# A change to a kernel

A Trainium2 kernel in Tile. Each change is traced through the code before it is run; then its result is given, and at the end why.

## The inputs

From the reference program:

~~~python
D_MODEL = 1024
BATCH = 1
SEQ = 256
DEPTH = 2
HEAD_DIM = 64
QBLK = 128
SPARSE_QCHUNK = 32
NEG_INF = -1e30
EPS = 1e-6
NSA_HEADS = 4
CMP_BLOCK = 32
CMP_STRIDE = 16
CMP_HIDDEN = 256
SEL_BLOCK = 64
SEL_TOPK = 8
NSA_WINDOW = 512
FORCE_BONUS = 1e4
SWA_HEADS = 4
SWA_KV_HEADS = 2
SWA_WINDOW = 128
MOBA_HEADS = 4
MOBA_BLOCK = 256
MOBA_TOPK = 3
MLA_HEADS = 4
MLA_Q_RANK = 384
MLA_KV_RANK = 128
MLA_NOPE = 64
MLA_ROPE = 32
MLA_V = 64
ROPE_THETA = 10000.0
N_BRANCH = 4
BRANCH_WIDTH = 256
N_GROUPS = 4
EXPERTS_PER_GROUP = 8
N_EXPERTS = N_GROUPS * EXPERTS_PER_GROUP
TOPK_IN_GROUP = 2
D_EXPERT = 256
MOE_BLOCK = 128
QK_NSA_Q = 0
QK_NSA_KC = 1
QK_NSA_KS = 2
QK_NSA_KW = 3
QK_SWA_Q = 4
QK_SWA_K = 5
QK_MOBA_Q = 6
QK_MOBA_K = 7
QK_MLA_Q = 8
QK_MLA_K = 9
N_QK = 10
D_IN = sum(IN_SIZES)
kernel_name = 'hybrid_nsa_swa_moba_mla_hmoe_trunk'
_drawn_inputs = setup_inputs
def setup_inputs(seed: int = 0) -> dict:
    key = jax.random.key(seed)
    ks = jax.random.split(key, 24)
    f32 = jnp.float32
    L = DEPTH
    D = D_MODEL
    def nrm(k, shape, fan_in, s=1.0):
        return (s * fan_in ** -0.5) * jax.random.normal(k, shape, f32)
    def gain(k, shape):
        return 1.0 + 0.05 * jax.random.normal(k, shape, f32)
    return {
        'x': jax.random.normal(ks[0], (BATCH, SEQ, D), f32),
        'c': jax.random.normal(ks[1], (BATCH, D), f32),
        'w_ada': nrm(ks[2], (L, D, 6 * D), D, 0.5),
        'b_ada': 0.02 * jax.random.normal(ks[3], (L, 6 * D), f32),
        'norm_gain': gain(ks[4], (L, 2, D)),
        'w_in': nrm(ks[5], (L, D, D_IN), D),
        'qk_gain': gain(ks[6], (L, N_QK, HEAD_DIM)),
        'cmp_pe': 0.02 * jax.random.normal(ks[7], (L, 2, CMP_BLOCK, HEAD_DIM), f32),
        'cmp_w1': nrm(ks[8], (L, 2, CMP_BLOCK * HEAD_DIM, CMP_HIDDEN), CMP_BLOCK * HEAD_DIM),
        'cmp_w2': nrm(ks[9], (L, 2, CMP_HIDDEN, HEAD_DIM), CMP_HIDDEN),
        'swa_sinks': jax.random.normal(ks[10], (L, SWA_HEADS), f32),
        'lat_gain_q': gain(ks[11], (L, MLA_Q_RANK)),
        'lat_gain_kv': gain(ks[12], (L, MLA_KV_RANK)),
        'rope_gain': gain(ks[13], (L, 2, MLA_ROPE)),
        'w_uq': nrm(ks[14], (L, MLA_Q_RANK, MLA_HEADS * (MLA_NOPE + MLA_ROPE)), MLA_Q_RANK),
        'w_ukv': nrm(ks[15], (L, MLA_KV_RANK, MLA_HEADS * (MLA_NOPE + MLA_V)), MLA_KV_RANK),
        'w_branch': nrm(ks[16], (L, N_BRANCH, BRANCH_WIDTH, D), BRANCH_WIDTH),
        'w_out': nrm(ks[17], (L, D, D), D),
        'w_coarse': nrm(ks[18], (L, D, N_GROUPS), D),
        'b_coarse': 0.01 * jax.random.normal(ks[19], (L, N_GROUPS), f32),
        'w_fine': nrm(ks[20], (L, D, N_EXPERTS), D),
        'b_fine': 0.01 * jax.random.normal(ks[21], (L, N_EXPERTS), f32),
        'w13': nrm(ks[22], (L, N_EXPERTS, D, 2 * D_EXPERT), D),
        'w2': nrm(ks[23], (L, N_EXPERTS, D_EXPERT, D), D_EXPERT),
    }
def setup_inputs(seed=0):
    import zlib
    import numpy as np
    out = dict(_drawn_inputs(seed))
    spreads = {}
    factors = {'qk_gain': 5.55,
     'cmp_pe': 8.0,
     'swa_sinks': 14.029,
     'lat_gain_q': 8.0,
     'lat_gain_kv': 6.852,
     'rope_gain': 7.624,
     'b_coarse': 7.047,
     'b_fine': 8.0}
    for name, (base, spread) in spreads.items():
        noise = np.random.default_rng([zlib.crc32(name.encode()), seed]).standard_normal(out[name].shape)
        drawn = base * np.exp(spread * noise) if base else spread * noise
        out[name] = jnp.asarray(drawn.astype(out[name].dtype))
    for name, factor in factors.items():
        out[name] = (out[name] * factor).astype(out[name].dtype)
    return out
~~~

## The kernel

This version passes the check below. Parts that the changes do not touch are left out, as marked.

~~~python
import math
from contextlib import ExitStack
import concourse.bass as bass
import concourse.tile as tile
from concourse import mybir
from concourse.bass import ds
from concourse._compat import with_exitstack
FT = mybir.dt.float32
FR = mybir.dt.float32r
I32 = mybir.dt.int32
U32 = mybir.dt.uint32
AF = mybir.ActivationFunctionType
OP = mybir.AluOpType
AX = mybir.AxisListType
S, D, DEPTH = 256, 1024, 2
KT = D // 128
EPS = 1e-6
NE, DE = 32, 256
CAP = 64
# ... lines 20 to 22 left out
CH = [(0, 512), (512, 396), (908, 512), (1420, 512), (1932, 384), (2316, 160)]
GATE0 = 2476
C_ID, C_DM, C_DW, C_MK, C_CM, C_VIS, C_COS, C_SIN, C_TRI, C_IOTA, C_EI, C_N = (
# ... lines 26 to 58 left out
def kernel_body(ctx, tc, x_in, c_in, w_ada, b_ada, norm_gain, w_in, qk_gain, cmp_pe, cmp_w1, cmp_w2,
# ... lines 60 to 62 left out
    V, A, G, T = nc.vector, nc.scalar, nc.gpsimd, nc.tensor
    SL = _slopes()
    cst = ctx.enter_context(tc.tile_pool(name="cst", bufs=1))
# ... lines 66 to 68 left out
    def dap(t, off, ap):
        return bass.AP(tensor=t.tensor, offset=t.offset + off, ap=ap)
    TAGS = {"q4": 8, "qk": 5, "VA": 1, "VB": 1, "VC": 1, "big8": 2, "o": 2, "oT": 2, "ws": 4, "hh": 1, "hl": 1,
            "gt": 4, "sm": 24, "smb": 6, "wr": 1, "cw2": 1, "G1": 1, "G2": 1}
    def T_(tag, shape, dt=FT):
        return sb.tile(shape, dt, name=tag, tag=tag, bufs=TAGS[tag])
    def at(shape, dt=FT):
        return ps.tile(shape, dt, name="at", tag="at", bufs=4)
    def mmb():
        return ps.tile([128, 512], FT, name="mm", tag="mm", bufs=4)
    plan, tiles, free = [], {}, {"ring": NRING, "q4": 0}
    nxt = [0]
    def unit(key, *dmas, tag="ring"):
        plan.append((key, dmas, tag))
    def advance():
        while nxt[0] < len(plan):
            key, dmas, tag = plan[nxt[0]]
# ... lines 86 to 88 left out
            if tag == "ring":
                t = sb.tile([128, 2048], FT, name="ring", tag="ring", bufs=NRING)
# ... lines 91 to 95 left out
            tiles[key] = t
            nxt[0] += 1
    def done(key):
        tiles.pop(key)
        free["q4" if key[0] == "w2" else "ring"] += 1
        advance()
    DIN = w_in.shape[2]
    def plan_key(key):
# ... lines 104 to 110 stand in the diff
            unit(key, (0, 4 * n, n, dap(w_in, (l * D + hf * 512) * DIN + c0,
                                        [[DIN, 128], [128 * DIN, 4], [1, n]])))
        elif kind == "cmp":
            _, _, i, hf = key
            unit(key, (0, 2048, 256, dap(cmp_w1, ((l * 2 + i) * 2048 + hf * 1024) * 256,
                                         [[256, 128], [128 * 256, 8], [1, 256]])))
        elif kind == "mla":
            unit(key, (0, 1152, 384, dap(w_uq, l * 384 * 384, [[384, 128], [128 * 384, 3], [1, 384]])),
                 (1152, 1664, None, dap(w_ukv, l * 128 * 512, [[512, 128], [1, 512]])))
        elif kind == "br":
            unit(key, (0, 2048, 1024, dap(w_branch, (l * 4 + key[2]) * 256 * D, [[D, 128], [128 * D, 2], [1, D]])))
        elif kind == "out":
            _, _, n, hf = key
            unit(key, (0, 2048, 512, dap(w_out, (l * D + hf * 512) * D + n * 512, [[D, 128], [128 * D, 4], [1, 512]])))
        elif kind == "w13":
            _, _, e, hf = key
            unit(key, (0, 2048, 512, dap(w13, ((l * NE + e) * D + hf * 512) * 512,
                                         [[512, 128], [128 * 512, 4], [1, 512]])))
        else:
            _, _, e, k = key
            unit(key, (0, 1024, None, dap(w2, ((l * NE + e) * DE + k * 128) * D, [[D, 128], [1, D]])), tag="q4")
    x = cst.tile([128, 2, D], FT, name="x")
    K = cst.tile([128, C_N], FT, name="K")
    crow = cst.tile([8, 128], FT, name="crow")
    A.dma_start(crow, dap(c_in, 0, [[128, 8], [1, 128]]))
    nc.sync.dma_start(K[:, :128], consts[:, :128])
    bada = cst.tile([12 * DEPTH, 512], FT, name="bada")
    A.dma_start(bada, dap(b_ada, 0, [[512, 12 * DEPTH], [1, 512]]))
    prow, wr, cw2 = {}, {}, {}
    def load_rows(l, eng):
        t = T_("smb", [R_N, 128])
        eng.dma_start(t[R_NORM:R_NORM + 16], dap(norm_gain, l * 2 * D, [[128, 16], [1, 128]]))
        eng.dma_start(t[R_QK:R_QK + 10].rearrange("p (a b) -> p a b", a=2),
                      dap(qk_gain, l * 640, [[64, 10], [0, 2], [1, 64]]))
        eng.dma_start(t[R_LQ:R_LQ + 3], dap(lat_gain_q, l * 384, [[128, 3], [1, 128]]))
        eng.dma_start(t[R_LKV:R_LKV + 1], dap(lat_gain_kv, l * 128, [[128, 1], [1, 128]]))
        eng.dma_start(t[R_PE:R_PE + 32], dap(cmp_pe, l * 4096, [[128, 32], [1, 128]]))
        prow[l] = t
    def load_weights(l):
        wr[l] = T_("wr", [128, KT, 40])
        G.memset(wr[l][:, :, 4:8], 0.0)
        G.dma_start(wr[l][:, :, 0:4], dap(w_coarse, l * D * 4, [[4, 128], [512, KT], [1, 4]]))
        G.dma_start(wr[l][:, :, 8:40], dap(w_fine, l * D * 32, [[32, 128], [4096, KT], [1, 32]]))
        cw2[l] = T_("cw2", [128, 2, 2, 64])
        G.dma_start(cw2[l], dap(cmp_w2, l * 2 * 256 * 64, [[64, 128], [16384, 2], [8192, 2], [1, 64]]))
    load_rows(0, A)
    rgain, sink, rb = [], [], []
    def load_rest():
        for l in range(DEPTH):
            t = cst.tile([128, 2, 32], FT, name=f"rgain{l}")
            G.dma_start(t, dap(rope_gain, l * 64, [[0, 128], [32, 2], [1, 32]]))
            rgain.append(t)
            t = cst.tile([128, 4], FT, name=f"sink{l}")
            G.dma_start(t, dap(swa_sinks, l * 4, [[0, 128], [1, 4]]))
            sink.append(t)
            t = cst.tile([128, 40], FT, name=f"rb{l}")
            G.memset(t[:, 4:8], -1e30)
            G.dma_start(t[:, 0:4], dap(b_coarse, l * 4, [[0, 128], [1, 4]]))
            G.dma_start(t[:, 8:40], dap(b_fine, l * 32, [[0, 128], [1, 32]]))
            rb.append(t)
        load_rows(1, G)
    ID = K[:, C_ID:C_ID + 128]
    one = cst.tile([128, 1], FT, name="one")
    V.memset(one, 1.0)
    ones = one.to_broadcast([128, 128])
    prm, prs, mlg, nsink = [], [], [], []
    def params(l):
        p = at([128, R_N])
        T.transpose(p, prow[l], ID[0:R_N, 0:R_N])
        t = cst.tile([128, R_N], FT, name=f"prm{l}")
        V.tensor_copy(t, p)
        prm.append(t)
        s = cst.tile([128, 10], FT, name=f"prs{l}")
        V.tensor_scalar(s, t[:, R_QK:R_QK + 10], 0.125, None, op0=OP.mult)
        prs.append(s)
        m = cst.tile([128, 2], FT, name=f"mlg{l}")
# ... lines 187 to 189 left out
        mlg.append(m)
    def sinks(l):
        n = cst.tile([128, 4], FT, name=f"nsink{l}")
        V.tensor_scalar(n, sink[l], -1.0, None, op0=OP.mult)
        nsink.append(n)
    def sm(n):
        return T_("sm", [128, n])
    def rsqrt(ss, n, inv, eng=None):
        v, y, t, u = sm(n), sm(n), sm(n), sm(n)
        E = eng or G
        E.tensor_scalar(v, ss, inv, EPS, op0=OP.mult, op1=OP.add)
        E.tensor_scalar(y.bitcast(I32), v.bitcast(I32), -0.5, float(0x5F3759DF), op0=OP.mult, op1=OP.add)
# ... lines 202 to 218 left out
    cs = cst.tile([128, KT], FT, name="cs")
    def silu_c():
        c = at([128, 8])
        T.transpose(c, crow, ID[0:8, 0:8])
        th, u = sm(8), sm(8)
        A.activation(th, c, AF.Tanh, scale=0.5)
        V.scalar_tensor_tensor(u, th, 1.0, c, op0=OP.add, op1=OP.mult)
        V.tensor_scalar(cs, u, 0.5, None, op0=OP.mult)
# ... lines 227 to 243 stand in the diff
            A.activation(st["r"], st["p"], AF.Copy)
        def cols():
# ... lines 246 to 286 stand in the diff
        j = T_("gt", [128, 512])
        A.activation(j, eng_in, AF.Square, accum_out=ss[:, 2 * n + t:2 * n + t + 1])
    def rstd_of(ss):
        s2 = sm(2)
        V.tensor_tensor(s2, ss[:, 0:2], ss[:, 2:4], op=OP.add)
        return rsqrt(s2, 2, 1.0 / D, V)
    def transpose_bank(src, q):
        p = at([128, 2, 256])
        for i in range(2):
            for t in range(2):
                kt = 2 * q + i
                T.transpose(p[:, i, 128 * t:128 * t + 128], src[:, t, 128 * kt:128 * kt + 128], ID)
        return p
    def split(hi, lo, src):
        A.activation(hi, src, AF.Copy)
        V.tensor_tensor(lo, src, hi, op=OP.subtract)
    H = {}
    def gemm_units(l, c, n, fin):
        st = {}
        def spl(k):
            w = tiles[("in", l, c, k // 4)][:, (k % 4) * n:(k % 4) * n + n]
            st[k] = T_("ws", [128, 2, 512], FR)
            split(st[k][:, 0, :n], st[k][:, 1, :n], w)
            if k % 4 == 3:
                done(("in", l, c, k // 4))
        def mm(k):
            if k == 0:
                st["p"] = [mmb(), mmb()]
            w = st.pop(k)
            hh, hl = H["hh"], H["hl"]
            for i, (a, b) in enumerate(((hh, 0), (hl, 0), (hh, 1))):
                for t in range(2):
                    T.matmul(st["p"][t][:, :n], a[:, k, 128 * t:128 * t + 128], w[:, b, :n],
                             start=k == 0 and i == 0, stop=k == KT - 1 and i == 2)
            if k == KT - 1:
                fin(st["p"])
        return [(lambda k=k: spl(k), lambda k=k: mm(k), ("in", l, c, k // 4)) for k in range(KT)]
    R, VV, GL = {}, {}, {}
    def chunk_fin(c):
        def f(p):
            def cp(dst, src):
                A.activation(dst, src, AF.Copy)
            if c < 4:
                R[c] = T_("q4", [128, 2, 512])
            for t in range(2):
# ... lines 332 to 337 left out
                elif c == 1:
# ... lines 339 to 343 left out
                    A.activation(GL["t"][:, t], q[:, 128:140], AF.Tanh, scale=0.5)
                elif c == 2:
# ... lines 346 to 350 left out
                elif c == 3:
# ... lines 352 to 355 left out
                elif c == 4:
# ... lines 357 to 366 left out
    def gate_units(l, b, h):
        st = {}
        def fin(p):
            st["t"] = []
            for t in range(2):
                g = T_("gt", [128, 512])
                A.activation(g, p[t], AF.Tanh, scale=0.5)
                st["t"].append(g)
        def proj(t):
            w = tiles[("br", l, b)]
            p = mmb()
            for k in range(2):
                T.matmul(p, OT[b][:, k, 128 * t:128 * t + 128], w[:, k * D + 512 * h:k * D + 512 * h + 512],
                         start=k == 0, stop=k == 1)
            g = st["t"][t]
            dst = H["mixed"][:, t, 512 * h:512 * h + 512]
# ... lines 383 to 391 left out
    def out_units(l):
        st = {"w": {}}
        def mixed_t(f):
            a, b = T_("q4", [128, 4, 256], FR), T_("q4", [128, 4, 256], FR)
            for q in range(2):
                p = transpose_bank(H["mixed"], 2 * f + q)
                split(a[:, 2 * q:2 * q + 2], b[:, 2 * q:2 * q + 2], p)
# ... lines 399 to 404 stand in the diff
                done(("out", l, n, f))
        def mm(f, n, k):
            if f == 0 and k == 0:
                st["acc", n] = [mmb(), mmb()]
            w = st["w"].pop((f, n, k))
            hi, lo = st["m", f]
            for j, (a, b) in enumerate(((hi, 0), (lo, 0), (hi, 1))):
                for t in range(2):
# ... lines 413 to 422 stand in the diff
                u[f] += [(lambda f=f, n=n, k=k: spl(f, n, k), lambda f=f, n=n, k=k: mm(f, n, k), ("out", l, n, f))
                         for k in range(4)]
        m = [(None, lambda f=f: mixed_t(f), None) for f in range(2)]
        return m, u
    def prep(raw, n, groups):
# ... lines 428 to 432 left out
        ss = sm(2 * n)
        V.tensor_reduce(ss.rearrange("p (t h) -> p t h", t=2), sq.rearrange("p t (h d) -> p t h d", d=64),
                        axis=AX.X, op=OP.add)
# ... lines 436 to 438 left out
        for col, heads, copies, dst in groups:
            h0 = col // 64
            for t in range(2):
                o = xn[:, t, dst:dst + 64 * heads * copies].rearrange("p (h c d) -> p h c d", c=copies, d=64)
                i = r4[:, t, h0:h0 + heads, None, :].to_broadcast([128, heads, copies, 64])
                s = y[:, t, h0:h0 + heads, None, None].to_broadcast([128, heads, copies, 64])
# ... lines 445 to 447 left out
    def pairs(xn, col, n, dst, gain):
        p = at([128, 2, 256])
        for i in range(n):
            for t in range(2):
                T.transpose(p[:, i, 128 * t:128 * t + 128], xn[:, t, col + 128 * i:col + 128 * i + 128], ID)
        V.tensor_scalar(dst, p[:, 0:n], gain, None, op0=OP.mult)
    def scores(qf, kf, j):
        p0, p1 = at([128, 2, 128]), at([128, 2, 256])
# ... lines 456 to 460 left out
    def biased(p, j, slopes, table):
# ... lines 462 to 464 left out
        if slopes is None:
            mk = tab[:, None, 0:128].to_broadcast([128, 2, 128])
# ... lines 467 to 475 left out
        m = sm(4)
        m3 = m.rearrange("p (t i) -> p t i", t=2)
        V.tensor_reduce(m3[:, 0], s[:, :, 0:128], axis=AX.X, op=OP.max, negate=True)
        V.tensor_reduce(m3[:, 1], s[:, :, 128:384], axis=AX.X, op=OP.max, negate=True)
        return s, m3
    def exps(s, m3, j, sinks):
        su = sm(4)
        su3 = su.rearrange("p (t i) -> p t i", t=2)
        es = None
        if sinks is not None:
            V.tensor_tensor(m3, m3, sinks[1][:, None, j:4:2].to_broadcast([128, 2, 2]), op=OP.min)
            es = sm(4)
            G.tensor_tensor(es.rearrange("p (t i) -> p t i", t=2), m3,
                            sinks[0][:, None, j:4:2].to_broadcast([128, 2, 2]), op=OP.add)
        for i in range(2):
            A.activation(s[:, i, 0:128], s[:, i, 0:128], AF.Exp, bias=m3[:, 0, i:i + 1], accum_out=su3[:, 0, i:i + 1])
            A.activation(s[:, i, 128:384], s[:, i, 128:384], AF.Exp, bias=m3[:, 1, i:i + 1],
# ... lines 493 to 518 left out
    def attend(qf, kf, vf, slopes, table, oall, gate=None, sinks=None, add=False):
        st = [{}, {}]
# ... lines 521 to 574 left out
    def g_nsa(l):
# ... lines 576 to 603 left out
        X = T_("q4", [128, 2, 16, 32])
# ... lines 605 to 628 left out
        A.activation(th, hid, AF.Tanh, scale=0.5)
        yield
        V.scalar_tensor_tensor(th, th, 1.0, hid, op0=OP.add, op1=OP.mult)
# ... lines 632 to 678 left out
        cm = K[:, C_CM:C_CM + 64].rearrange("p (t n) -> p t n", t=2)
# ... lines 680 to 685 left out
        V.tensor_tensor(s, s, b32(m), op=OP.subtract)
# ... lines 687 to 709 left out
        V.tensor_tensor(tmp, o2, bc(rcc), op=OP.mult)
        G.tensor_tensor(oa, oa, tmp, op=OP.add)
# ... lines 712 to 743 left out
    def g_mla(l):
# ... lines 745 to 781 left out
        for t in range(2):
            p = at([128, 384])
            for k in range(3):
                T.matmul(p, cT[:, k, 128 * t:128 * t + 128], w[:, 384 * k:384 * k + 384], start=k == 0, stop=k == 2)
            p2 = at([128, 512])
            T.matmul(p2, cT[:, 3, 128 * t:128 * t + 128], w[:, 1152:1664], start=True, stop=True)
            A.activation(q[:, t], p, AF.Copy)
            A.activation(kv[:, t], p2, AF.Copy)
# ... lines 790 to 795 left out
        ss = sm(24)
# ... lines 797 to 800 left out
        V.tensor_reduce(s3[:, 0], sq4[:, :, :, 0:64], axis=AX.X, op=OP.add)
        V.tensor_reduce(s3[:, 1], sq4[:, :, :, 64:96], axis=AX.X, op=OP.add)
# ... lines 803 to 805 left out
        V.tensor_reduce(s3[:, 2], sk, axis=AX.X, op=OP.add)
# ... lines 807 to 811 left out
        V.tensor_tensor(rot[:, :, 0:4], q4[:, :, :, 64:96], y[:, 1, :, :, None].to_broadcast([128, 2, 4, 32]),
                        op=OP.mult)
        for t in range(2):
            G.tensor_tensor(rot[:, t, 0:4], rot[:, t, 0:4], rgain[l][:, 0, None, :].to_broadcast([128, 4, 32]),
                            op=OP.mult)
            G.tensor_tensor(rot[:, t, 4], rot[:, t, 4], rgain[l][:, 1], op=OP.mult)
        V.tensor_tensor(f[:, 0, :, :, 0:64], q4[:, :, :, 0:64], y[:, 0, :, :, None].to_broadcast([128, 2, 4, 64]),
                        op=OP.mult)
        V.tensor_tensor(f[:, 1, :, :, 0:64], kv4[:, :, :, 0:64], y[:, 2, :, :, None].to_broadcast([128, 2, 4, 64]),
                        op=OP.mult)
        yield
        for t in range(2):
            co = K[:, C_COS + 16 * t:C_COS + 16 * t + 16][:, None, :].to_broadcast([128, 5, 16])
            si = K[:, C_SIN + 16 * t:C_SIN + 16 * t + 16][:, None, :].to_broadcast([128, 5, 16])
# ... lines 826 to 832 left out
        V.tensor_tensor(ro[:, :, :, 0:16], ro[:, :, :, 0:16], tm[:, :, :, 0:16], op=OP.subtract)
        V.tensor_tensor(ro[:, :, :, 16:32], ro[:, :, :, 16:32], tm[:, :, :, 16:32], op=OP.add)
        V.tensor_copy(f[:, 0, :, :, 64:96], ro[:, :, 0:4])
        V.tensor_copy(f[:, 1, :, :, 64:96], ro[:, :, 4:5].to_broadcast([128, 2, 4, 32]))
        yield
        qk = []
        for i in range(2):
            for hp in range(2):
                p = at([96, 2, 256])
                for j in range(2):
                    for t in range(2):
                        T.transpose(p[:, j, 128 * t:128 * t + 128], f[:, i, t, 2 * hp + j], ID)
                d = T_("qk", [96, 2, 256])
                V.tensor_scalar(d, p, mlg[l][0:96, i:i + 1], None, op0=OP.mult)
                qk.append(d)
                yield
        od = T_("o", [128, 2, 4, 64])
        yield from attend(lambda h: qk[h // 2][:, h % 2], lambda h: qk[2 + h // 2][:, h % 2],
                          lambda h, k: kv4[:, k, h, 64:128], None, C_MK, od)
        yield from o_transposed(od, 3)
    AHEAD = 3
# ... lines 854 to 864 stand in the diff
                base += gemm_units(l, o[1], CH[o[1]][1], chunk_fin(o[1]))
            else:
                base += gate_units(l, o[1], o[2])
            if o == ("g", 3, 0):
                cut = len(base)
        every = len(base) / len(ada)
        fill, n = gemm_units(l, 0, CH[0][1], chunk_fin(0)), 0
        if l + 1 < DEPTH:
            base.insert(30, (None, lambda: params(l + 1), None))
        for i, b in enumerate(base):
            fill.append(b)
            if i == cut + 2:
                fill.append(m[0])
            while n < len(ada) and i + 1 >= (n + 1) * every * 0.97:
# ... lines 879 to 885 stand in the diff
        seen = set()
        def add(key):
            if key is not None and key not in seen:
                seen.add(key)
                plan_key(key)
# ... lines 891 to 896 stand in the diff
                    for j in range(2):
                        for k in range(2):
# ... lines 899 to 904 stand in the diff
                        add(("w13", l, 2 * p + e, hf))
                for k in range(2):
                    for e in range(2):
                        add(("w2", l, 2 * p + e, k))
    def mixers(l):
        fill = fills[l]
        pos = {"s": 0, "m": 0}
        def splits():
            while pos["s"] < len(fill) and pos["s"] < pos["m"] + AHEAD + 1:
                s = fill[pos["s"]]
# ... lines 915 to 919 left out
        def step():
            splits()
            m = fill[pos["m"]]
# ... lines 923 to 925 left out
            elif pos["s"] <= pos["m"] or (m[0] is None and m[2] is not None and m[2] not in tiles):
# ... lines 927 to 929 left out
            pos["m"] += 1
            pos["s"] = max(pos["s"], pos["m"])
            return True
        free["q4"] = 0
        rs = rstd_of(H["ss"])
# ... lines 935 to 940 stand in the diff
        A.activation(xn[:, 1], x[:, 1], AF.Copy, scale=rs[:, 1:2])
        H["hh"] = T_("hh", [128, KT, 256], FR)
        H["hl"] = T_("hl", [128, KT, 256], FR)
        a, b = MOD[l, "A1"], MOD[l, "sh1"]
        for q in range(4):
            p = transpose_bank(xn, q)
            h = T_("gt", [128, 2, 256])
            for i in range(2):
                kt = 2 * q + i
                V.tensor_scalar(h[:, i], p[:, i], a[:, kt:kt + 1], b[:, kt:kt + 1], op0=OP.mult, op1=OP.add)
            split(H["hh"][:, 2 * q:2 * q + 2], H["hl"][:, 2 * q:2 * q + 2], h)
        R.clear()
        OT.clear()
        H["mixed"] = T_("big8", [128, 2, D])
# ... lines 955 to 960 left out
        while pos["m"] < len(fill) or alive:
# ... lines 962 to 966 left out
                    advance()
            while pos["m"] < len(fill) and (credit >= 1 or not alive):
                if not step():
                    assert alive, fill[pos["m"]]
                    break
# ... lines 972 to 1009 stand in the diff
            for t in range(2):
                V.max(m[:, t], v[:, t])
            for t in range(2):
                V.max_index(i[:, t], m[:, t], v[:, t])
        mc, ic, gi = T_("sm", [128, 2, 8]), T_("sm", [128, 2, 8], U32), sm(2)
        top(L[:, :, 0:8], mc, ic)
        V.tensor_copy(gi, ic[:, :, 0])
        ng = T_("sm", [128, 2, 4])
        V.tensor_tensor(ng, ei[:, None, 0:4].to_broadcast([128, 2, 4]), gi[:, :, None].to_broadcast([128, 2, 4]),
# ... lines 1019 to 1021 left out
        V.scalar_tensor_tensor(lm4, ng[:, :, :, None].to_broadcast([128, 2, 4, 8]), -1e30, lf, op0=OP.mult, op1=OP.add)
        m2, i2, fi = T_("sm", [128, 2, 8]), T_("sm", [128, 2, 8], U32), sm(4)
        top(lm, m2, i2)
        fi3 = fi.rearrange("p (t i) -> p t i", t=2)
        V.tensor_copy(fi3, i2[:, :, 0:2])
        o12 = T_("smb", [128, 2, 2, 32])
        V.tensor_tensor(o12, ei[:, None, None, :].to_broadcast([128, 2, 2, 32]),
# ... lines 1029 to 1034 stand in the diff
        T.matmul(p[:, 1], ones, oh[:, 0], start=True, stop=False)
# ... lines 1036 to 1041 stand in the diff
        A.activation(ec, ec, AF.Exp)
        A.activation(e2, e2, AF.Exp)
        V.scalar_tensor_tensor(rk, p[:, 0:2], 1.0, oh, op0=OP.add, op1=OP.mult)
# ... lines 1045 to 1050 stand in the diff
            w3 = w1.rearrange("p (t i) -> p t i", t=2)
            V.reciprocal(w3[:, :, 0], den)
            V.tensor_scalar(w3[:, :, 0], w3[:, :, 0], 0.5, None, op0=OP.mult)
# ... lines 1054 to 1066 stand in the diff
        for t in range(2):
            V.tensor_tensor(sel[:, t], iota[:, None, :].to_broadcast([128, n, 64]),
                            rks[:, t, :, None].to_broadcast([128, n, 64]), op=OP.is_equal)
        return sel
    def selection_t(sel, n):
        p = at([128, n // 2, 256])
        for i in range(n // 2):
            for t in range(2):
                T.transpose(p[:, i, 128 * t:128 * t + 128],
                            sel[:, t, 2 * i:2 * i + 2].rearrange("p e s -> p (e s)").bitcast(FT), ID)
        st = T_("qk", [128, n // 2, 256], FR)
        A.activation(st, p, AF.Copy)
        return st
    def slot_weights(sel, ws, n):
        p = at([128, n // 2])
        for i in range(n):
            for t in range(2):
                T.matmul(p[64 * (i % 2):64 * (i % 2) + 64, i // 2:i // 2 + 1], sel[:, t, i].bitcast(FT),
                         ws[:, t, i:i + 1], start=t == 0, stop=t == 1)
        w = sm(n // 2)
        V.tensor_copy(w, p)
        return w
    def gather_bank(l, sel, n, q, xg, eng):
        m = 64 * n
        p = at([128, 2, m])
        for i in range(2):
            kt = 2 * q + i
            c = 0
            for t in range(2):
                for src in (H["hh"], H["hl"]):
                    T.matmul(p[:, i], src[:, t, 128 * kt:128 * kt + 128], sel[:, t].rearrange("p e s -> p (e s)"),
                             start=c == 0, stop=c == 3)
                    c += 1
        for i in range(2):
            kt = 2 * q + i
            a, b = MOD[l, "A2"][:, kt:kt + 1], MOD[l, "sh2"][:, kt:kt + 1]
            if eng is V:
                V.tensor_scalar(xg[:, kt], p[:, i], a, b, op0=OP.mult, op1=OP.add)
            else:
                A.activation(xg[:, kt], p[:, i], AF.Identity, bias=b, scale=a)
    def swiglu(p):
        th = T_("gt", [128, 256])
        A.activation(th, p[:, 0:256], AF.Tanh, scale=0.5)
        g = T_("gt", [128, 256])
        V.scalar_tensor_tensor(g, th, 1.0, p[:, 0:256], op0=OP.add, op1=OP.mult)
        V.tensor_tensor(g, g, p[:, 256:512], op=OP.mult)
        return g
    def hidden_t(g):
        p = at([128, 2, 128])
        for k in range(2):
            T.transpose(p[:, k], g[:, 128 * k:128 * k + 128], ID)
# ... lines 1118 to 1127 stand in the diff
            for t in range(2):
                for j in range(2):
                    T.matmul(acc[t][n], st[:, 128 * t:128 * t + 128], ys[n][:, j], start=first and j == 0,
                             stop=last and j == 1)
    def more_rounds(l):
        tot = nc.values_load(NRt[0:1, 16:17], min_val=0, max_val=3)
        with tc.If(tot > 0):
            with tc.For_i(0, NE // 2) as pi:
                rks = T_("sm", [128, 2, 2])
                V.tensor_copy(rks, rk[:, :, ds(2 * pi, 2)])
                wsl = T_("sm", [128, 2, 2])
                V.tensor_copy(wsl, W[:, :, ds(2 * pi, 2)])
                rounds = nc.values_load(NRt[0:1, ds(pi, 1)], min_val=0, max_val=3)
                with tc.For_i(0, rounds):
                    V.tensor_scalar(rks, rks, float(-CAP), None, op0=OP.add)
                    sel = selection(rks, 2)
                    st = selection_t(sel, 2)
                    w = slot_weights(sel, wsl, 2)
                    xg = T_("big8", [128, KT, 128])
                    for q in range(4):
                        gather_bank(l, sel, 2, q, xg, V)
                    p = at([128, 512])
                    for k in range(KT):
                        for e in range(2):
                            t = T_("gt", [128, 512])
                            nc.sync.dma_start(t, w13[l, ds(2 * pi + e, 1), 128 * k:128 * k + 128, :]
                                              .rearrange("a p n -> p (a n)"))
                            T.matmul(p[64 * e:64 * e + 64], xg[:, k, 64 * e:64 * e + 64], t, start=k == 0,
                                     stop=k == KT - 1)
                    gT = hidden_t(swiglu(p))
                    ys = []
                    for n in range(2):
                        p = at([128, 512])
                        for k in range(2):
                            for e in range(2):
                                t = T_("gt", [128, 512])
                                nc.sync.dma_start(t, w2[l, ds(2 * pi + e, 1), 128 * k:128 * k + 128,
# ... lines 1165 to 1184 stand in the diff
            SEL[q] = selection(rk[:, :, 4 * q:4 * q + 4], 4)
            XG[q] = T_("big8", [128, KT, 256])
        def prep_t(q):
            ST[q] = selection_t(SEL[q], 4)
            SW[q] = slot_weights(SEL[q], W[:, :, 4 * q:4 * q + 4], 4)
        def prep_g(q, b):
            gather_bank(l, SEL[q], 4, b, XG[q], V if b % 2 else A)
        def first(p):
            q, i = divmod(p, 2)
            h = at([128, 512])
            for k in range(KT):
                for e in range(2):
                    w = tiles[("w13", l, 2 * p + e, k // 4)]
                    c = 128 * i + 64 * e
                    T.matmul(h[64 * e:64 * e + 64], XG[q][:, k, c:c + 64], w[:, (k % 4) * 512:(k % 4) * 512 + 512],
                             start=k == 0, stop=k == KT - 1)
# ... lines 1201 to 1204 left out
        def second(p, gT):
            ys = []
            for n in range(2):
                y = at([128, 512])
                for k in range(2):
                    for e in range(2):
# ... lines 1211 to 1225 stand in the diff
        acc = [[mmb(), mmb()], [mmb(), mmb()]]
        prev = None
        for p in range(NP):
            q, i = divmod(p, 2)
            if p:
                g = first(p)
            nxt = q + 1 < NP // 2
            ys = None
            if prev is not None:
                ys = second(p - 1, prev)
# ... lines 1236 to 1242 left out
            if ys:
                pp = p - 1
                scatter(acc, ST[pp // 2][:, pp % 2], ys, pp == 0, False)
        p = NP - 1
        ys = second(p, prev)
        scatter(acc, ST[p // 2][:, p % 2], ys, False, True)
        last = l == DEPTH - 1
# ... lines 1250 to 1256 stand in the diff
                else:
                    square_sum(H["ss"], t, n, x[:, t, c:c + 512])
    plan_all()
    free["ring"] -= NRING - 2
    advance()
    nc.sync.dma_start(x, dap(x_in, 0, [[D, 128], [128 * D, 2], [1, D]]))
# ... lines 1263 to 1266 left out
    H["ss"] = sm(4)
    for n in range(2):
        for t in range(2):
            square_sum(H["ss"], t, n, x[:, t, 512 * n:512 * n + 512])
    params(0)
    for u in ada_units(0, 0):
# ... lines 1273 to 1276 left out
_INS = ['x', 'c', 'w_ada', 'b_ada', 'norm_gain', 'w_in', 'qk_gain', 'cmp_pe', 'cmp_w1', 'cmp_w2', 'swa_sinks',
        'lat_gain_q', 'lat_gain_kv', 'rope_gain', 'w_uq', 'w_ukv', 'w_branch', 'w_out', 'w_coarse', 'b_coarse',
        'w_fine', 'b_fine', 'w13', 'w2']
_OUT = ((1, S, D), 'float32')
def kernel(**inputs):
# ... lines 1282 to 1288 left out
    for name in _INS:
        a = _np.ascontiguousarray(inputs[name])
        arrays[f"in_{name}_dram"] = a
        args.append(nc.dram_tensor(f"in_{name}_dram", a.shape, _mybir.dt.from_np(a.dtype), kind="ExternalInput").ap())
    k = shape_constants()
    arrays["in_consts_dram"] = k
    args.append(nc.dram_tensor("in_consts_dram", k.shape, _mybir.dt.from_np(k.dtype), kind="ExternalInput").ap())
    args.append(nc.dram_tensor("out_0_dram", _OUT[0], _mybir.dt.from_np(_np.dtype(_OUT[1])),
# ... lines 1297 to 1301 left out
~~~

## The check

Each version is built for the chip and then run in the instruction-level simulator with its race detector on. The run must end, and the outputs must be finite and agree with the reference within bounds. A version can fail by a data race, a semaphore race, a deadlock, NaN or inf, wrong values, a read of memory that it has not written, or a refusal by the build. The simulator fills memory that was never written with NaN and refuses most reads of bytes that still belong to an earlier tile. Tile gives a tile its slot at its first write; tiles of one tag take their slots in the order in which the code first writes them, while other ready work may be reordered; a deadlock over slots is found when the kernel is built.

## Change 1, to the kernel above

~~~diff
--- before.py
+++ after.py
@@ -104,7 +104,11 @@
         kind, l = key[0], key[1]
         if kind == "ada":
             _, _, g, k = key
-            unit(key, (0, 2048, None, dap(w_ada, (l * D + k * 128) * 6 * D + g * 2048, [[6 * D, 128], [1, 2048]])))
+            if g < 2:
+                unit(key, (0, 2048, None, dap(w_ada, (l * D + k * 128) * 6 * D + g * 2048, [[6 * D, 128], [1, 2048]])))
+            else:
+                unit(key, (0, 2048, 1024, dap(w_ada, (l * D + k * 256) * 6 * D + (g + 2) * 1024,
+                                              [[6 * D, 128], [128 * 6 * D, 2], [1, 1024]])))
         elif kind == "in":
             _, _, c, hf = key
             c0, n = CH[c] if c < 6 else (GATE0 + (c - 6) * 512, 512)
@@ -227,17 +231,20 @@
     MOD = {}
     def ada_units(l, g):
         st = {}
+        wide = g < 2
+        nk = KT if wide else KT // 2
         def mm(k):
             if k == 0:
                 st["p"] = mmb()
-                for j in range(4):
-                    i = l * 12 + g * 4 + j
+                for j in range(4 if wide else 2):
+                    i = l * 12 + (4 * g + j if wide else 2 * (g + 2) + j)
                     T.matmul(st["p"][32 * j:32 * j + 32], ID[0:12 * DEPTH, i:i + 1].to_broadcast([12 * DEPTH, 32]),
                              bada, start=True, stop=False)
             w = tiles[("ada", l, g, k)]
             for j in range(4):
-                T.matmul(st["p"][32 * j:32 * j + 32], cs[:, k:k + 1].to_broadcast([128, 32]), w[:, 512 * j:512 * j + 512],
-                         start=False, stop=k == KT - 1)
+                kt = k if wide else 2 * k + j // 2
+                T.matmul(st["p"][32 * j:32 * j + 32], cs[:, kt:kt + 1].to_broadcast([128, 32]),
+                         w[:, 512 * j:512 * j + 512], start=k == 0 and j >= 2 and not wide, stop=k == nk - 1)
             done(("ada", l, g, k))
         def evac():
             st["r"] = T_("gt", [128, 512])
@@ -246,41 +253,51 @@
             p = at([128, 4, 128])
             for b in range(4):
                 T.transpose(p[:, b], st["r"][:, 128 * b:128 * b + 128], ID)
-            m = cst.tile([128, 4, 4], FT, name=f"mod{l}{g}")
-            V.tensor_copy(m.rearrange("p j b -> p b j"), p[:, :, 0:128:32])
-            m = m.rearrange("p j b -> p (j b)")
-            if g == 0:
-                MOD[l, "sh1"], MOD[l, "sc1"] = m[:, 0:8], m[:, 8:16]
-            elif g == 1:
-                MOD[l, "sh2"] = m[:, 8:16]
+            if wide:
+                m = cst.tile([128, 4, 4], FT, name=f"mod{l}{g}")
+                V.tensor_copy(m.rearrange("p j b -> p b j"), p[:, :, 0:128:32])
+                m = m.rearrange("p j b -> p (j b)")
+                if g == 0:
+                    MOD[l, "sh1"], MOD[l, "sc1"] = m[:, 0:8], m[:, 8:16]
+                else:
+                    MOD[l, "sh2"] = m[:, 8:16]
             else:
-                MOD[l, "sc2"] = m[:, 0:8]
+                m = cst.tile([128, 2, 4], FT, name=f"mod{l}{g}")
+                V.tensor_copy(m.rearrange("p j b -> p b j"), p[:, :, 0:64:32])
+                V.tensor_tensor(m.rearrange("p j b -> p b j"), m.rearrange("p j b -> p b j"), p[:, :, 64:128:32],
+                                op=OP.add)
+                MOD[l, "sc2"] = m.rearrange("p j b -> p (j b)")
             if g != 1:
                 i = 0 if g == 0 else 1
                 a = cst.tile([128, 8], FT, name=f"A{i}{l}")
                 V.scalar_tensor_tensor(a, MOD[l, f"sc{i + 1}"], 1.0, prm[l][:, R_NORM + 8 * i:R_NORM + 8 * i + 8],
                                        op0=OP.add, op1=OP.mult)
                 MOD[l, f"A{i + 1}"] = a
+        def bias():
+            p = at([128, 40])
+            for k in range(KT):
+                T.matmul(p, MOD[l, "sh2"][:, k:k + 1].to_broadcast([128, 128]), wr[l][:, k], start=k == 0,
+                         stop=k == KT - 1)
+            MOD[l, "rb"] = cst.tile([128, 40], FT, name=f"rbias{l}")
+            V.tensor_tensor(MOD[l, "rb"], p, rb[l], op=OP.add)
         def rows():
-            if g == 2:
-                p = at([128, 40])
-                for k in range(KT):
-                    T.matmul(p, MOD[l, "sh2"][:, k:k + 1].to_broadcast([128, 128]), wr[l][:, k], start=k == 0,
-                             stop=k == KT - 1)
-                MOD[l, "rb"] = cst.tile([128, 40], FT, name=f"rbias{l}")
-                V.tensor_tensor(MOD[l, "rb"], p, rb[l], op=OP.add)
-            j0 = 0 if g == 1 else 2
-            t = T_(f"G{g}", [128, D])
+            i = 1 if g == 1 else 2
+            t = T_(f"G{i}", [128, D])
             for n in range(2):
-                j = j0 + n
                 p = at([128, 512])
-                T.matmul(p, one[32 * j:32 * j + 1].to_broadcast([1, 128]), st["r"][32 * j:32 * j + 1, :], start=True, stop=True)
+                js = (n,) if wide else (n, n + 2)
+                for j in js:
+                    T.matmul(p, one[32 * j:32 * j + 1].to_broadcast([1, 128]), st["r"][32 * j:32 * j + 1, :],
+                             start=j == js[0], stop=j == js[-1])
                 A.activation(t[:, 512 * n:512 * n + 512], p, AF.Copy, scale=0.5 if g == 1 else 1.0)
-            MOD[l, f"g{g}"] = t
-        u = [(None, lambda k=k: mm(k), ("ada", l, g, k)) for k in range(KT)]
+            MOD[l, f"g{i}"] = t
+        u = [(None, lambda k=k: mm(k), ("ada", l, g, k)) for k in range(nk)]
         u.append((None, evac, None))
-        u.append((None, cols, None))
-        if g:
+        if g != 3:
+            u.append((None, cols, None))
+        if g == 1:
+            u.append((None, bias, None))
+        if g % 2:
             u.append((None, rows, None))
         return u
     def square_sum(ss, t, n, eng_in):
@@ -399,6 +416,7 @@
             st["m", f] = (a, b)
         def spl(f, n, k):
             w = tiles[("out", l, n, f)][:, 512 * k:512 * k + 512]
+            V.tensor_tensor(w, w, MOD[l, "g1"][:, 512 * n:512 * n + 512], op=OP.mult)
             st["w"][f, n, k] = T_("ws", [128, 2, 512], FR)
             split(st["w"][f, n, k][:, 0], st["w"][f, n, k][:, 1], w)
             if k == 3:
@@ -413,10 +431,7 @@
                     T.matmul(st["acc", n][t], a[:, k, 128 * t:128 * t + 128], w[:, b], start=f == 0 and k == 0 and j == 0,
                              stop=f == 1 and k == 3 and j == 2)
             if f == 1 and k == 3:
-                residual1(l, n, st["acc", n])
-                if n == 1:
-                    router_half(l, 0)
-                    router_half(l, 1)
+                residual1(n, st["acc", n])
         u = [[], []]
         for f in range(2):
             for n in range(2):
@@ -854,11 +869,16 @@
     RATE = 1.35
     ORDER = [("c", 1), ("c", 2), ("c", 3), ("g", 0, 0), ("g", 0, 1), ("c", 4), ("c", 5), ("g", 1, 0), ("g", 1, 1),
              ("g", 2, 0), ("g", 2, 1), ("g", 3, 0), ("g", 3, 1)]
+    PRE = {1: ada_units(1, 1)}
     def fill_list(l):
-        ada = ada_units(l, 1) + ada_units(l, 2)
+        ada = ada_units(l, 2) if l else ada_units(0, 1) + ada_units(0, 2)
+        if l:
+            ada = PRE[l][6:] + ada
         if l + 1 < DEPTH:
             ada += ada_units(l + 1, 0)
         m, u = out_units(l)
+        def rh():
+            H["rh"] = router_half(l, 0)
         base = []
         for o in ORDER:
             if o[0] == "c":
@@ -879,7 +899,7 @@
                 fill.append(ada[n])
                 n += 1
         fill += ada[n:]
-        fill += u[0][:4] + [m[1]] + u[0][4:] + u[1]
+        fill += u[0][:4] + [m[1]] + u[0][4:] + u[1][:6] + [(None, rh, None)] + u[1][6:]
         return fill
     fills = [fill_list(l) for l in range(DEPTH)]
     def plan_all():
@@ -891,6 +911,13 @@
         for k in range(KT):
             add(("ada", 0, 0, k))
         for l in range(DEPTH):
+            if l:
+                for k in range(4):
+                    add(("ada", l, 1, k))
+                for k in range(2):
+                    add(("in", l, 0, k))
+                for k in range(4, 6):
+                    add(("ada", l, 1, k))
             for i, u in enumerate(fills[l]):
                 add(u[2])
                 if i == CMP_AT:
@@ -899,6 +926,8 @@
                             add(("cmp", l, k, j))
                 if i == MLA_AT:
                     add(("mla", l))
+            for k in range(4):
+                add(("ada", l, 3, k))
             for p in range(NE // 2):
                 for hf in range(2):
                     for e in range(2):
@@ -935,6 +964,9 @@
         if l == 0:
             load_rest()
         load_weights(l)
+        if l:
+            for u in PRE[l][:6]:
+                u[1]()
         splits()
         xn = T_("big8", [128, 2, D])
         V.tensor_scalar(xn[:, 0], x[:, 0], rs[:, 0:1], None, op0=OP.mult)
@@ -972,38 +1004,41 @@
                 credit -= 1
         free["q4"] += 4
         advance()
-    def add_to_x(t, n, p, g, eng=None):
-        m = T_("gt", [128, 512])
+    def add_to_x(t, n, p):
         c = slice(512 * n, 512 * n + 512)
-        V.tensor_tensor(m, p, g[:, c], op=OP.mult)
-        (eng or V).tensor_tensor(x[:, t, c], x[:, t, c], m, op=OP.add)
-    def residual1(l, n, acc):
+        V.tensor_tensor(x[:, t, c], x[:, t, c], p, op=OP.add)
+    def residual1(n, acc):
         if n == 0:
             H["ss"] = sm(4)
         for t in range(2):
-            add_to_x(t, n, acc[t], MOD[l, "g1"], G if n == 0 or t == 1 else V)
+            add_to_x(t, n, acc[t])
         for t in range(2):
             square_sum(H["ss"], t, n, x[:, t, 512 * n:512 * n + 512])
     def router_half(l, n):
         if n == 0:
             H["h2"] = T_("big8", [128, KT, 256])
-        a = MOD[l, "A2"]
-        for q in (2 * n, 2 * n + 1):
-            p = transpose_bank(x, q)
+            H["lg"] = [at([128, 40]), at([128, 40])]
+        a, h2 = MOD[l, "A2"], H["h2"]
+        p = {q: transpose_bank(x, q) for q in (2 * n, 2 * n + 1)}
+        for q in p:
             for i in range(2):
                 kt = 2 * q + i
-                V.tensor_scalar(H["h2"][:, kt], p[:, i], a[:, kt:kt + 1], None, op0=OP.mult)
+                if q % 2:
+                    A.activation(h2[:, kt], p[q][:, i], AF.Copy, scale=a[:, kt:kt + 1])
+                else:
+                    V.tensor_scalar(h2[:, kt], p[q][:, i], a[:, kt:kt + 1], None, op0=OP.mult)
+        def mm():
+            for k in range(4 * n, 4 * n + 4):
+                for t in range(2):
+                    T.matmul(H["lg"][t], h2[:, k, 128 * t:128 * t + 128], wr[l][:, k], start=k == 0, stop=k == KT - 1)
+        return mm
     rk = cst.tile([128, 2, NE], FT, name="rk")
     W = cst.tile([128, 2, NE], FT, name="W")
     NRt = cst.tile([1, 17], I32, name="NRt")
-    def route(l, rs):
+    def route(l, rs, filler):
         L = T_("smb", [128, 2, 40])
-        h2 = H["h2"]
-        for t in range(2):
-            p = at([128, 40])
-            for k in range(KT):
-                T.matmul(p, h2[:, k, 128 * t:128 * t + 128], wr[l][:, k], start=k == 0, stop=k == KT - 1)
-            V.scalar_tensor_tensor(L[:, t], p, rs[:, t:t + 1], MOD[l, "rb"], op0=OP.mult, op1=OP.add)
+        for t in range(2):
+            V.scalar_tensor_tensor(L[:, t], H["lg"][t], rs[:, t:t + 1], MOD[l, "rb"], op0=OP.mult, op1=OP.add)
         ei = K[:, C_EI:C_EI + 32]
         lf = L[:, :, 8:40].rearrange("p t (g e) -> p t g e", g=4)
         def top(v, m, i):
@@ -1029,6 +1064,7 @@
                         fi3[:, :, :, None].to_broadcast([128, 2, 2, 32]), op=OP.is_equal)
         oh = T_("smb", [128, 2, 32])
         V.tensor_tensor(oh, o12[:, :, 0], o12[:, :, 1], op=OP.add)
+        filler(1)
         p = at([128, 3, 32])
         tri = K[:, C_TRI:C_TRI + 128]
         T.matmul(p[:, 0], tri, oh[:, 0], start=True, stop=True)
@@ -1036,6 +1072,7 @@
         T.matmul(p[:, 1], tri, oh[:, 1], start=False, stop=True)
         for t in range(2):
             T.matmul(p[:, 2], ones, oh[:, t], start=t == 0, stop=t == 1)
+        V.scalar_tensor_tensor(H["hl"][:, 1], x[:, 1], rs[:, 1:2], H["hh"][:, 1], op0=OP.mult, op1=OP.subtract)
         ec, e2, den, w1 = T_("sm", [128, 2, 4]), sm(2), sm(2), sm(4)
         G.tensor_tensor(ec, L[:, :, 0:4], mc[:, :, 0:1].to_broadcast([128, 2, 4]), op=OP.subtract)
         G.tensor_tensor(e2, m2[:, :, 1], m2[:, :, 0], op=OP.subtract)
@@ -1045,6 +1082,13 @@
         V.tensor_scalar(rk, rk, -1.0, None, op0=OP.add)
         cm = sm(16)
         V.tensor_reduce(cm[0:1], p[0:1, 2].rearrange("p (a b) -> p a b", b=2), axis=AX.X, op=OP.max)
+        def further():
+            nr = sm(17)
+            V.tensor_scalar(nr[0:1, 0:16], cm[0:1], float(CAP), None, op0=OP.is_gt)
+            for m in (2, 3):
+                V.scalar_tensor_tensor(nr[0:1, 0:16], cm[0:1], float(m * CAP), nr[0:1, 0:16], op0=OP.is_gt, op1=OP.add)
+            V.tensor_reduce(nr[0:1, 16:17], nr[0:1, 0:16], axis=AX.X, op=OP.max)
+            V.tensor_copy(NRt, nr[0:1])
         def weights():
             V.tensor_reduce(den, ec, axis=AX.X, op=OP.add)
             V.scalar_tensor_tensor(den, e2, 1.0, den, op0=OP.add, op1=OP.mult)
@@ -1054,13 +1098,7 @@
             V.tensor_tensor(w3[:, :, 1], w3[:, :, 0], e2, op=OP.mult)
             V.tensor_tensor(o12, o12, w3[:, :, :, None].to_broadcast([128, 2, 2, 32]), op=OP.mult)
             V.tensor_tensor(W, o12[:, :, 0], o12[:, :, 1], op=OP.add)
-            nr = sm(17)
-            V.tensor_scalar(nr[0:1, 0:16], cm[0:1], float(CAP), None, op0=OP.is_gt)
-            for m in (2, 3):
-                V.scalar_tensor_tensor(nr[0:1, 0:16], cm[0:1], float(m * CAP), nr[0:1, 0:16], op0=OP.is_gt, op1=OP.add)
-            V.tensor_reduce(nr[0:1, 16:17], nr[0:1, 0:16], axis=AX.X, op=OP.max)
-            V.tensor_copy(NRt, nr[0:1])
-        return weights
+        return further, weights
     iota = K[:, C_IOTA:C_IOTA + 64]
     def selection(rks, n):
         sel = T_("qk", [128, 2, n, 64], FR)
@@ -1118,10 +1156,11 @@
         t = T_("o", [128, 2, 128])
         A.activation(t, p, AF.Copy)
         return t
-    def weighted(p, w):
+    def weighted(p, w, gate):
+        g = T_("gt", [128, 512])
+        V.scalar_tensor_tensor(g, p, w, gate, op0=OP.mult, op1=OP.mult)
         y = T_("ws", [128, 2, 512], FR)
-        A.activation(y[:, 0], p, AF.Copy, scale=w)
-        V.scalar_tensor_tensor(y[:, 1], p, w, y[:, 0], op0=OP.mult, op1=OP.subtract)
+        split(y[:, 0], y[:, 1], g)
         return y
     def scatter(acc, st, ys, first, last):
         for n in range(2):
@@ -1165,20 +1204,31 @@
                                                         512 * n:512 * n + 512].rearrange("a p n -> p (a n)"))
                                 T.matmul(p[64 * e:64 * e + 64], gT[:, k, 64 * e:64 * e + 64], t, start=k == 0,
                                          stop=k == 1)
-                        ys.append(weighted(p, w))
+                        ys.append(weighted(p, w, MOD[l, "g2"][:, 512 * n:512 * n + 512]))
                     acc = [[mmb(), mmb()], [mmb(), mmb()]]
                     scatter(acc, st[:, 0], ys, True, True)
                     for t in range(2):
                         for n in range(2):
-                            add_to_x(t, n, acc[t][n], MOD[l, "g2"])
+                            add_to_x(t, n, acc[t][n])
     def experts(l):
+        units = ada_units(l, 3)
+        def filler(n):
+            for _ in range(n):
+                units.pop(0)[1]()
+        filler(2)
+        H["rh"]()
+        mm = router_half(l, 1)
         rs = rstd_of(H["ss"])
         H["hh"] = T_("hh", [128, 2, D], FR)
         H["hl"] = T_("hl", [128, 2, D], FR)
-        weights = route(l, rs)
         for t in range(2):
             A.activation(H["hh"][:, t], x[:, t], AF.Copy, scale=rs[:, t:t + 1])
-            V.scalar_tensor_tensor(H["hl"][:, t], x[:, t], rs[:, t:t + 1], H["hh"][:, t], op0=OP.mult, op1=OP.subtract)
+        xs = T_("ws", [128, 1024])
+        G.tensor_scalar(xs, x[:, 0], rs[:, 0:1], None, op0=OP.mult)
+        G.tensor_tensor(H["hl"][:, 0], xs, H["hh"][:, 0], op=OP.subtract)
+        mm()
+        filler(1)
+        further, weights = route(l, rs, filler)
         NP = NE // 2
         SEL, ST, SW, XG = {}, {}, {}, {}
         def prep_sel(q):
@@ -1211,15 +1261,17 @@
                         w = tiles[("w2", l, 2 * p + e, k)]
                         T.matmul(y[64 * e:64 * e + 64], gT[:, k, 64 * e:64 * e + 64], w[:, 512 * n:512 * n + 512],
                                  start=k == 0, stop=k == 1)
-                ys.append(weighted(y, SW[p // 2][:, p % 2:p % 2 + 1]))
+                ys.append(weighted(y, SW[p // 2][:, p % 2:p % 2 + 1], MOD[l, "g2"][:, 512 * n:512 * n + 512]))
             for k in range(2):
                 for e in range(2):
                     done(("w2", l, 2 * p + e, k))
             return ys
         prep_sel(0)
+        further()
         for b in range(4):
             prep_g(0, b)
         weights()
+        filler(2)
         more_rounds(l)
         g = first(0)
         prep_t(0)
@@ -1250,7 +1302,7 @@
         H["ss"] = sm(4)
         for n in range(2):
             for t in range(2):
-                add_to_x(t, n, acc[t][n], MOD[l, "g2"], G if t else V)
+                add_to_x(t, n, acc[t][n])
                 c = 512 * n
                 if last:
                     nc.sync.dma_start(dap(out, t * 128 * D + c, [[D, 128], [1, 512]]), x[:, t, c:c + 512])
~~~

### Trace

1. The hunks in order.
- `plan_key`: for g ≥ 2 the "ada" ring tile becomes 2 row blocks × 1024 columns at column `(g + 2) * 1024`.
- `mm`: for g = 2, 3, `nk` = 4 and four quadrants of one "mm" bank.
- `cols`, `bias`, `rows`: narrow groups add two partial sums; `bias` moves to g = 1; `rows` for g = 3 accumulates two matmuls into one "at" tile.
- `spl` in `out_units`: scales the ring tile in place by `g1`; `residual1` loses the gate.
- `fill_list`, `plan_all`, `mixers`: `PRE[1]` runs six units early; `rh` is inserted; new plan order.
- `router_half`: two "at" tiles `H["lg"]`, ScalarE takes odd q, matmuls deferred.
- `route`: `filler(1)`, `hl[:, 1]`, `further` split off.
- `weighted`: gate `g2` applied through a "gt" tile.
- `experts`: group 3 as filler, `xs` in "ws", GpSimd writes `hl[:, 0]`.

2. Do the narrow "ada" indices match? Tile column 512·j holds row block j // 2 and half j % 2, and `kt = 2 * k + j // 2`. Trip k = 0 uses kt 0, 0, 1, 1, trip k = 2 uses 4, 4, 5, 5, and trip k = 3 uses 6, 6, 7, 7. Column offsets are 4096 (sc2) and 5120 (g2). The bias rows `2 * (g + 2) + j` are 8, 9 and 10, 11, which are the 512-wide rows at those offsets. The last DMA of layer 1 reaches row 1024 + 768 + 128 + 127 = 2047 and column 6143, both in bounds.

3. Are the start flags sound? Quadrants 0 and 1 start with the `bada` matmul. Quadrants 2 and 3 start through `k == 0 and j >= 2 and not wide`. The Trainium skill, "PSUM — Partial Sum Buffer", states that a first matmul clears bits only in the quadrants it writes, so the four groups are independent. All these operands start at partition 0. All 128 partitions are written before `evac` copies them.

4. `cols` for g = 2 copies `p[:, :, 0:64:32]` (columns 0, 32) and adds `p[:, :, 64:128:32]` (columns 64, 96). That pairs j = 0 with 2 and j = 1 with 3, the even and odd kt halves of the same output columns. The add has one PSUM input, which is legal. `sc2` comes out [128, 8] in (j b) order.

5. `rows` for g = 3, where `js = (n, n + 2)`:
`T.matmul(p, one[32 * j:32 * j + 1]..., st["r"][32 * j:32 * j + 1, :], start=j == js[0], stop=j == js[-1])`.
Trip n = 0 reads operands at partition 0, then partition 64. Trip n = 1 reads at 32, then 96. Both matmuls of a trip write all 128 partitions × 512 fp32 columns of the same `p`, one 2 KiB bank. The Trainium skill, "TensorE: Matmul & The Clock Gate", states that the row tile follows the operands' start partition and that small-K matmuls in distinct row groups run concurrently, starting a few nanoseconds apart. The contraction here is 1 row, so the pair uses row tiles 0 and 64, then 32 and 96. Does anything separate the two writes? They are adjacent on the TensorE queue. Both depend on the same `evac` copy and the same slot, so the second has no wait of its own. Tile gives two TensorE instructions on one tile queue order only. The PSUM page says that different row tiles must not access one bank at once, and that software has to synchronise them. In the old code each `p` took a single matmul with `start=True, stop=True`. The pair is now an unordered write of one bank from two row tiles, reached in layer 0 at the last `filler(2)`.

6. Filler count. Group 3 has `mm` 0 to 3, `evac` and `rows`: six units. The calls are `filler(2)`, `filler(1)`, `filler(1)` in `route`, and `filler(2)`, which total six. `MOD[l, "g2"]` is therefore written before `more_rounds` and `second` read it. The keys `("ada", l, 3, k)` are planned ahead of the w13 keys. `NRING` and the middle of `advance` are left out, so their presence in `tiles` is not decided here.

7. "at" slots, 4 in number. `rh` writes two transpose banks, released after the `h2` copies. `H["rh"]()` first writes both `lg` tiles with k = 0 to 3. `router_half(l, 1)` then takes two banks for q = 2, 3, so all four are live. Those two release after their copies, which need only `x` and `A2`. The `lg` tiles release after the `L` lines, before the count tile `p` is written. VectorE reads `p[2]` and ScalarE reads `p[3]`, separate tiles in separate banks. Each `lg[t]` has its own bank with start at k = 0 and stop at k = 7. No cycle forms.

8. Does `rh` read finished `x`? `u[1][:6]` covers n = 0, k = 0 to 3, whose last matmul unit calls `residual1(0, ...)`, plus two units of n = 1. q = 0, 1 read columns 0 to 511 only. `h2` takes a "big8" slot after `mixed` is last read by `m[1]`, and `xn` and the tile `f` of `g_mla` are released by then, so two slots suffice.

9. "mm" slots, 4 in number. The four out accumulators release at `residual1`, before group 3 takes one. That bank is evacuated before the expert `acc` tiles are first written. In layer 1, `PRE[1][:6]` holds one bank while chunk 0 takes two, three in all. The interleaving with later chunks is partly in left-out lines.

10. Gate folding. `spl` multiplies `w_out` columns 512·n onward by `g1`, whose rows are equal across partitions, so scaling before the matmul equals scaling after it. `rows` for g = 1 precedes the out units, because the loop over `base` appends it to `fill` well before them. In `weighted`, `(p * w) * gate` scales each slot row by column, and the scatter is linear. `split` keeps the hi and lo parts. `bias` follows `cols` of g = 1, which sets `sh2`, and `load_weights(l)` precedes it.

11. `hh` and `hl`. ScalarE writes both halves of `hh`. GpSimd writes `xs`, 4096 bytes like the other "ws" tiles, and then `hl[:, 0]`, touching SBUF only. VectorE writes `hl[:, 1]` inside `route`, before `prep_g` reads it. On a GpSimd instruction with a float32r output, the Trainium skill does not say, so this stays open as a possible build refusal. `further()` reads `cm`, written in `route`, and writes `NRt` before `values_load`.

12. Weighing. The indices, flags, gates and visible slot counts close on printed lines. The fault of step 5 rests on printed lines, occurs on every schedule, and has no line that closes it. The float32r output on GpSimd and the ring depth would be met earlier, at build, but both are only possible. The forecast is a PSUM bank conflict between the two row-tile matmuls in `rows` for g = 3, reported as a data race.

Verdict before the run: it fails with a data race (chance of passing: 20 in 100).

### Result

The version failed with a data race.

~~~text
PsumBankConflict: PSUM bank conflict (core 0): PE WRITE(at_3070) and the earlier PE WRITE(at_3070) both use PSUM bank 3, partitions 0-31, and nothing orders them: the earlier instruction is PE instruction #1399 and engine PE is only synchronized with PE instructions through #1390. PSUM collision: two Tensor Engine matmuls from different row tiles (stationary operands at SBUF partitions 0 and 64, tiling mode 32x128) write the same PSUM bank quadrant (partitions 0-127 and 0-127) without ordering. The PE array runs different row tiles of one tiling mode concurrently; on trn2 this is NRT error 1004 (PSUM_COLLISION) at 4 or more fp32 columns per matmul and silently wrong sums at 1-2 columns.
Prior Instruction I-3071 :  PE Matmult wait:S[Activation_49]>=293 out=[dt.float32@at_3070_set:[[512, 128], [1, 512]]] in=[dt.float32@gt_3067_set:[[512, 1], [1, 512]], dt.float32@one_79_set:[[1, 1], [0, 128]]] start_tensor_calc=True stop_tensor_calc=False tile_size=(32, 128) tile_position=(0, 0) 
Current Instruction I-3072 :  PE Matmult out=[dt.float32@at_3070_set:[[512, 128], [1, 512]]] in=[dt.float32@gt_3067_set+32768:[[512, 1], [1, 512]], dt.float32@one_79_set+64:[[1, 1], [0, 128]]] start_tensor_calc=False stop_tensor_calc=True tile_size=(32, 128) tile_position=(64, 0)  update:S[PE_49]+=2
~~~

## Trying a fix

Step 5 found this fault: at_3070 is the tile p of rows for g = 3, trip n = 0. I-3071 and I-3072 are its j = 0 and j = 2 matmuls, in row tiles 0 and 64. Both matmuls need the same row tile.

~~~diff
--- before.py
+++ after.py
@@ -288,5 +288,5 @@
                 js = (n,) if wide else (n, n + 2)
                 for j in js:
-                    T.matmul(p, one[32 * j:32 * j + 1].to_broadcast([1, 128]), st["r"][32 * j:32 * j + 1, :],
+                    T.matmul(p, ID[:, 32 * j:32 * j + 1].to_broadcast([128, 128]), st["r"],
                              start=j == js[0], stop=j == js[-1])
                 A.activation(t[:, 512 * n:512 * n + 512], p, AF.Copy, scale=0.5 if g == 1 else 1.0)
~~~

A broadcast identity column picks row 32 * j of st["r"] over all 128 partitions, so both matmuls of a trip span the full row range and queue order suffices. The evac copy writes every row, and zero weights add exact zeros. No tile or slot is added. The float32r output on GpSimd passed the build. Remaining risks are later faults hidden so far, in layer 1, in the left-out ring lines or in the values. Chance of passing: 84 in 100.

The patched version passed the check.

The pass confirms that the pair in `rows` for g = 3 is now ordered; the patched version was not run on a chip. The patch cures the fault and keeps the two accumulated halves. It gives up the one-row contractions, also for g = 1, which had no conflict. "Both matmuls need the same row tile" is too strict: one matmul over a summed column would also do. No other printed place needs mending.

## Why change 1 failed

The rule that decides the case is in the Trainium skill, "PSUM — Partial Sum Buffer": different row tiles may not access one bank at the same time, and software has to order them. Before the change the operands had the same partition offsets, but each `p` took a single matmul with `start=True, stop=True`.

A chip would likely be harmed (not run): that page gives error 1004 at 4 or more fp32 columns per matmul, and these matmuls write 512.

The trace in hindsight. Step 5 decided it. The run reached the group 3 `rows`, so the build accepted the float32r output on GpSimd (step 11) and found no slot cycle (steps 7 and 9), and the group 3 ring tiles were present (step 6). The patched version keeps those lines and the gate folding of step 10, and its pass bears them out together. The n = 1 pair at partitions 32 and 96 was not reported, and the patch removes that conflict too. Steps 6 and 9 rested partly on left-out lines.

To carry over. When a change makes several small-contraction matmuls write one PSUM tile, accumulating or not, check the start partition of each one's operands. If they fall in different row tiles of one tiling mode and write the same PSUM bank quadrant, queue order on TensorE does not separate them.
